# A change to a kernel

A Trainium2 kernel in Tile for eight cores. Each change is traced through the code before it is run; then its result is given, and at the end why.

## The inputs

From the reference program:

~~~python
D_MODEL = 1024
BATCH = 1
SEQ = 512
DEPTH = 2
EXPAND = 2
BRANCH = EXPAND * D_MODEL
N_HEADS = 16
QK_HALF = 64
V_DIM = 2 * QK_HALF
QK_WIDTH = N_HEADS * 2 * QK_HALF
N_MIXERS = 2
CHUNK = 128
SGU_GROUPS = 16
SGU_GROUP_DIM = BRANCH // SGU_GROUPS
N_BUCKETS = 32
MAX_DISTANCE = 128
Q_BLOCK = 128
EPS = 1e-6
N_ATTN = (DEPTH + 1) // 2
N_SGU = DEPTH // 2
kernel_name = "hybrid_diffattn_chunked_sgu"
_drawn_inputs = setup_float32
def setup_float32(seed: int = 0) -> dict:
    key = jax.random.key(0)
    ks = jax.random.split(key, 17)
    f32 = jnp.float32
    n = lambda k, shape, s: jax.random.normal(k, shape, f32) * s
    return {
        "x": n(ks[0], (BATCH, SEQ, D_MODEL), 1.0),
        "rel_bias": n(ks[1], (N_BUCKETS, N_HEADS), 0.5),
        "attn_norm": 1.0 + n(ks[2], (N_ATTN, D_MODEL), 0.02),
        "attn_w_in": n(ks[3], (N_ATTN, D_MODEL, 2 * QK_WIDTH + 2 * BRANCH), D_MODEL ** -0.5),
        "attn_lam_q1": n(ks[4], (N_ATTN, QK_HALF), 0.1),
        "attn_lam_k1": n(ks[5], (N_ATTN, QK_HALF), 0.1),
        "attn_lam_q2": n(ks[6], (N_ATTN, QK_HALF), 0.1),
        "attn_lam_k2": n(ks[7], (N_ATTN, QK_HALF), 0.1),
        "attn_subln": 1.0 + n(ks[8], (N_ATTN, V_DIM), 0.02),
        "attn_w_out": n(ks[9], (N_ATTN, BRANCH, D_MODEL), BRANCH ** -0.5),
        "sgu_norm": 1.0 + n(ks[10], (N_SGU, D_MODEL), 0.02),
        "sgu_w_in": n(ks[11], (N_SGU, D_MODEL, 3 * BRANCH), D_MODEL ** -0.5),
        "sgu_v_norm": 1.0 + n(ks[12], (N_SGU, BRANCH), 0.02),
        "sgu_w_s": n(ks[13], (N_SGU, SGU_GROUPS, CHUNK, CHUNK), CHUNK ** -0.5),
        "sgu_b_s": 1.0 + n(ks[14], (N_SGU, SGU_GROUPS, CHUNK), 0.02),
        "sgu_w_out": n(ks[15], (N_SGU, BRANCH, D_MODEL), BRANCH ** -0.5),
        "final_norm": 1.0 + n(ks[16], (D_MODEL,), 0.02),
    }
def setup_float32(seed=0):
    import zlib
    import numpy as np
    out = dict(_drawn_inputs(seed))
    spreads = {}
    factors = {'attn_lam_k1': 3.421,
     'attn_lam_q2': 3.625,
     'attn_subln': 5.257,
     'sgu_norm': 3.438,
     'sgu_v_norm': 8.0,
     'sgu_b_s': 6.214,
     'final_norm': 2.856}
    for name, (base, spread) in spreads.items():
        noise = np.random.default_rng([zlib.crc32(name.encode()), seed]).standard_normal(out[name].shape)
        drawn = base * np.exp(spread * noise) if base else spread * noise
        out[name] = __import__('jax').numpy.asarray(drawn.astype(out[name].dtype))
    for name, factor in factors.items():
        out[name] = (out[name] * factor).astype(out[name].dtype)
    return out
def setup_inputs():
    return {k: jnp.asarray(v).astype(jnp.bfloat16) for k, v in setup_float32(0).items()}
~~~

## The kernel

This version passes the check below.

~~~python
import math
import numpy as np
import concourse.bass as bass
from concourse import mybir
from concourse.libnrt import PhysicalAddress, get_dma_mask_from_physical, logical_to_physical_core_id
AF = mybir.ActivationFunctionType
OP = mybir.AluOpType
AX = mybir.AxisListType
BF = mybir.dt.bfloat16
F32 = mybir.dt.float32
CORE = ("core_a", "core_b", "hbm")
ALL = [list(range(8))]
EPS = 1e-6
def input_shard_spec():
    return {
        "rel_bias": (None, CORE),
        "sgu_v_norm": (None, CORE),
        "sgu_w_s": (None, CORE, None, None),
        "sgu_b_s": (None, CORE, None),
    }
def _bucket(n):
    if n < 16:
        return n
    big = 16 + int(np.float32(np.log(np.float32(n) / np.float32(16))) / np.float32(math.log(8.0)) * np.float32(16))
    return min(big, 31)
def kernel(tc, ins, outs):
    nc = tc.nc
    V, S, G, T, SP = nc.vector, nc.scalar, nc.gpsimd, nc.tensor, nc.sync
    import ml_dtypes
    cst = np.zeros((128, 384), np.float32)
    cst[:, 0:128] = np.eye(128)
    cst[:, 128:256] = np.eye(128)[::-1]
    cst[:, 256:384] = np.triu(np.ones((128, 128)))
    oh = np.zeros((33, 640), np.float32)
    for j in range(640):
        n = 511 - j
        if n >= 0:
            oh[_bucket(n), j] = 1.0
        else:
            oh[32, j] = 1.0
    cst_d = nc.inline_tensor(cst.astype(ml_dtypes.bfloat16), name="cst_tab")
    oh_d = nc.inline_tensor(oh.astype(ml_dtypes.bfloat16), name="oh_tab")
    rb_d = nc.dram_tensor("rb_scratch", [2, 640], BF)
    I32 = mybir.dt.int32
    lam_init = 0.8 - 0.6 * math.exp(0.0)
    with tc.sbuf_pool(name="sb", bufs=1) as sb, tc.sbuf_pool(name="wk", bufs=3) as wk, \
         tc.psum_pool(name="ps", bufs=8) as psp:
        def t(name, shape, dt=BF):
            return sb.tile(shape, dt, name=name)
        def ps(name, shape, dt=F32, tag="P"):
            return psp.tile(shape, dt, name=name, tag=tag, bufs={"P": 3, "S": 3, "O": 2}[tag])
        yA = [t(f"yA{h}", [128, 8, 64]) for h in range(2)]
        hA = [t(f"hA{i}", [128, 2, 8, 64]) for i in range(4)]
        vss = t("vss", [128, 8, 4], F32)
        R2 = t("R2", [128, 8, 64])
        zA = [t(f"zA{h}", [128, 8, 64]) for h in range(2)]
        fin_all = t("fin_all", [64, 8, 1024])
        shared = [*yA, *hA, R2, vss, *zA, fin_all]
        with tc.collective(replica_groups=ALL, shared_outs=[s[:] for s in shared], sems=14) as cc, \
                tc.manual_schedule():
            sem = iter(cc.sems)
            def a2a(dst, src):
                s = next(sem)
                inc = cc.remote_dma_broadcast_einops(dst[:], src, remote_sem=s, rearrange="R p (S f) -> S p R f")
                cc.wait_inc(s, inc, acquire=[dst[:]])
            def ag(dst, src, pat="R p f -> S p R f"):
                s = next(sem)
                inc = cc.remote_dma_broadcast_einops(dst[:], src, remote_sem=s, repeat=pat)
                cc.wait_inc(s, inc, acquire=[dst[:]])
            def after(d, other):
                tc.add_manual_dep(d.ins, other.ins.name, mybir.DependencyInfo(
                    mybir.DependencyClass.Sync, mybir.DependencyReason.DATA), reason="keep the link free")
            xs = sb.tile([128, 4, 1024], BF, name="xs", tag="xs")
            C = t("C", [128, 384])
            ident, Jm, triT = C[:, 0:128], C[:, 128:256], C[:, 256:384]
            ohs = t("ohs", [33, 640])
            tab = t("tab", [33, 2])
            grow = t("grow", [27, 128])
            lv = t("lv", [1, 4, 64])
            warmt = t("warmt", [128, 128])
            jkt = t("jkt", [128, 1024])
            dex = t("dex", [128, 1], F32)
            dsq = t("dsq", [128, 1], F32)
            V.memset(warmt[:], 0.0)
            V.memset(tab[32:33, :], -1e30)
            Gx = t("Gx", [128, 1024])
            gsrc = ins["attn_norm"][0:1, :]
            SP.dma_start(out=Gx[:], in_=bass.AP(gsrc.tensor, gsrc.offset, [[0, 128], [1, 1024]]))
            SP.dma_start(out=C[:], in_=cst_d[:])
            for i in range(3):
                (SP if i == 2 else S).dma_start(out=xs[:, i, :], in_=ins["x"][0, i * 128:(i + 1) * 128, :])
            S.activation(dex[:], warmt[:, 0:1], AF.Tanh)
            SP.dma_start(out=ohs[:], in_=oh_d[:])
            SP.dma_start(out=tab[0:32, :], in_=ins["rel_bias"][:, :])
            pid = SP.partition_id()
            for i, nm_ in enumerate(["attn_lam_q1", "attn_lam_q2", "attn_lam_k1", "attn_lam_k2"]):
                G.dma_start(out=lv[:, i, :], in_=ins[nm_][:, :])
            ones = t("ones", [128, 128])
            G.memset(ones[:], 1.0)
            onef = t("onef", [128, 128], F32)
            G.memset(onef[:], 1.0)
            epst = t("epst", [128, 1], F32)
            G.memset(epst[:], EPS)
            exps = t("exps", [128, 4, 4], F32)
            for i, e in enumerate((-0.5, 0.5, -1.0, -2.0)):
                G.memset(exps[:, i, :], e)
            ptmp = t("ptmp", [128, 4], F32)
            bsr = t("bsr", [128, 256])
            G.memset(bsr[:], 0.0)
            halfs = t("halfs", [128, 128])
            G.memset(halfs[:], 0.5)
            def gpow(out, in_, add, e):
                p, n = in_.shape[0], in_.shape[1]
                if add is not None:
                    G.tensor_scalar(ptmp[0:p, 0:n], in_, add, None, OP.add)
                    in_ = ptmp[0:p, 0:n]
                G.tensor_tensor(out, in_, exps[0:p, (-0.5, 0.5, -1.0, -2.0).index(e), 0:n], OP.pow)
            wi = ins["attn_w_in"][0].rearrange("(k p) (s c) -> p k s c", p=128, c=256)
            w = sb.tile([128, 4, 8, 256], BF, name="w", tag="w")
            def load_w(s, a, b):
                return SP.dma_start(out=w[:, s, a:b, :], in_=wi[:, a:b, bass.ds(pid + 8 * s, 1), :])
            wl = [load_w(0, 0, 4), load_w(0, 4, 8)]
            SP.dma_start(out=xs[:, 3, :], in_=ins["x"][0, 384:512, :])
            for s_ in range(1, 4):
                for a_ in (0, 4):
                    wl.append(load_w(s_, a_, a_ + 4))
                    if s_ > 1 or a_:
                        after(wl[-1], wl[-3])
            def warm(n):
                wt_ = ps("warm", [128, 128])
                for _ in range(n):
                    T.matmul(wt_[:], warmt[:], warmt[:], start=True, stop=True)
            warm(34)
            rsb = t("rsb", [2, 640])
            gc = t("gc", [128, 27], F32)
            Gb = t("Gb", [128, 2, 512])
            hT = t("hT", [128, 8, 512])
            hG = t("hG", [128, 8, 512])
            ss = t("ss", [128, 4], F32)
            jkv = t("jkv", [128, 1024])
            rs = t("rs", [128, 4], F32)
            dR = t("dR", [128, 4, 128], F32)
            tps = {}
            def xg_(i):
                return hT[:, 2 * i:2 * i + 2, :].rearrange("p k f -> p (k f)")
            def gmul(i):
                V.tensor_tensor(xg_(i), xs[:, i, :], Gx[:], OP.mult)
            def square(i):
                S.activation(jkt[:], xs[:, i, :], AF.Square, scale=1.0 / 32, accum_out=ss[:, i:i + 1])
            def turn(i):
                for hf in range(2):
                    tps[i, hf] = tp = ps("tp", [128, 4, 128], BF, tag="PS"[hf])
                    for k in range(4):
                        T.transpose(tp[:, k, :], xg_(i)[:, (hf * 4 + k) * 128:(hf * 4 + k + 1) * 128], ident)
            def turned(i, hf):
                dst = hG[:, hf * 4:hf * 4 + 4, i * 128:(i + 1) * 128]
                if hf == 0 or i == 3:
                    V.tensor_copy(dst, tps[i, hf][:])
                else:
                    S.activation(dst, tps[i, hf][:], AF.Copy)
            def rstd(a, b):
                gpow(rs[:, a:b], ss[:, a:b], EPS, -0.5)
                for i in range(a, b):
                    V.tensor_scalar(dR[:, i, :], ident, rs[:, i:i + 1], None, OP.mult)
            square(0)
            gmul(0)
            turn(0)
            gmul(1)
            turned(0, 0)
            turned(0, 1)
            turn(1)
            gmul(2)
            turned(1, 0)
            turned(1, 1)
            V.tensor_tensor_reduce(jkv[:], xs[:, 1, :], xs[:, 1, :], 1.0 / 1024, 0.0, OP.mult, OP.add, ss[:, 1:2])
            qT = [t(f"qT{h}", [128, 512]) for h in range(2)]
            kT = [t(f"kT{h}", [128, 512]) for h in range(2)]
            vs = t("vs", [128, 4, 256])
            sg = t("sg", [128, 4, 256])
            R = t("R", [128, 512], F32)
            pq = [ps("pj", [128, 512]) for h in range(2)]
            def qproj(r, kh):
                for h in range(2):
                    for k in range(kh * 4, kh * 4 + 4):
                        T.matmul(pq[h][:, r:r + 256], w[:, 0, k, h * 128:(h + 1) * 128], hG[:, k, r:r + 256],
                                 start=(k == 0), stop=(k == 7))
            def kproj(h):
                pj = ps("pj", [128, 512])
                for k in range(8):
                    T.matmul(pj[:], w[:, 1, k, h * 128:(h + 1) * 128], hG[:, k, :], start=(k == 0), stop=(k == 7))
                return pj
            def qe(h):
                V.scalar_tensor_tensor(qT[h][:], pq[h][:], 0.125, R[:], OP.mult, OP.mult)
            def ke(h, pj):
                V.tensor_tensor(kT[h][:], pj[:], R[:], OP.mult)
            pvs = {}
            def proj_n(s_, b):
                pvs[s_, b] = pj = ps("pjv", [128, 256])
                for k in range(8):
                    T.matmul(pj[:], hG[:, k, b * 128:(b + 1) * 128], w[:, s_, k, :], start=(k == 0), stop=(k == 7))
            def v_(b):
                S.activation(vs[:, b, :], pvs[2, b][:], AF.Copy, scale=rs[:, b:b + 1])
            def gate(b):
                th = wk.tile([128, 256], F32, name="th", bufs=2)
                S.activation(th[:], pvs[3, b][:], AF.Tanh, scale=hrs[:, b:b + 1])
                V.scalar_tensor_tensor(sg[:, b, :], th[:], 1.0, pvs[3, b][:], OP.add, OP.mult)
            nm = t("nm", [128, 2, 4, 2], F32)
            ll = t("ll", [128, 2, 4, 2], F32)
            rl = t("rl", [128, 2, 4], F32)
            sps_, Ps, sSs, dgs, pts, aTs, ops = {}, {}, {}, {}, {}, {}, {}
            def SC(h, i):
                n = (i + 1) * 128
                for f in range(2):
                    sps_[h, i, f] = sp = ps("sp", [128, 512], tag="S")
                    lo, hi = 64 * f, 64 * f + 64
                    T.matmul(sp[:, 0:n], qT[h][lo:hi, i * 128:(i + 1) * 128], kT[h][lo:hi, 0:n], start=True, stop=True)
            def MX(h, i):
                n = (i + 1) * 128
                for f in range(2):
                    sSs[h, i, f] = sS = wk.tile([128, 512], F32, name="sS", bufs=4)
                    V.tensor_tensor_reduce(sS[:, 0:n], sps_[h, i, f][:, 0:n], Gb[:, h, 512 - n:512], -1.0, 3e38,
                                           OP.add, OP.min, nm[:, h, i, f:f + 1])
            def EX(h, i):
                n = (i + 1) * 128
                Ps[h, i] = P = wk.tile([128, 2, n], BF, name=f"P{i}", bufs=2)
                for f in range(2):
                    S.activation(P[:, f, 0:n], sSs[h, i, f][:, 0:n], AF.Exp, scale=-1.0, bias=nm[:, h, i, f:f + 1],
                                 accum_out=ll[:, h, i, f:f + 1])
            def CF(h, i, eng):
                l1, l2 = ll[:, h, i, 0:1], ll[:, h, i, 1:2]
                dgs[h, i] = dg = wk.tile([128, 128], BF, name="dg", bufs=4)
                V.reciprocal(rl[:, h, i:i + 1], l2)
                eng.tensor_scalar(dg[:], idn[:], rl[:, h, i:i + 1], l1, OP.mult, OP.mult)
            def PT(h, i):
                P, dg = Ps[h, i], dgs[h, i]
                pts[h, i] = pt = ps("pt", [128, 512], tag="S" if (h, i) == (1, 2) else "P")
                for j in range(i + 1):
                    T.matmul(pt[:, j * 128:(j + 1) * 128], P[:, 0, j * 128:(j + 1) * 128], ident, start=True, stop=False)
                    T.matmul(pt[:, j * 128:(j + 1) * 128], P[:, 1, j * 128:(j + 1) * 128], dg[:], start=False, stop=True)
            def EV(h, i, eng):
                n = (i + 1) * 128
                aTs[h, i] = aT = wk.tile([128, 512], BF, name="aT", bufs=4)
                if eng is S:
                    S.activation(aT[:, 0:n], pts[h, i][:, 0:n], AF.Copy)
                else:
                    V.tensor_copy(aT[:, 0:n], pts[h, i][:, 0:n])
            def PT10():
                pts[1, 1] = pt = ps("pt", [128, 512])
                for i, c in ((1, 0), (0, 256)):
                    P, dg = Ps[1, i], dgs[1, i]
                    for j in range(i + 1):
                        o = pt[:, c + j * 128:c + j * 128 + 128]
                        T.matmul(o, P[:, 0, j * 128:(j + 1) * 128], ident, start=True, stop=False)
                        T.matmul(o, P[:, 1, j * 128:(j + 1) * 128], dg[:], start=False, stop=True)
            def EV10():
                aT = wk.tile([128, 512], BF, name="aT", bufs=4)
                V.tensor_copy(aT[:, 0:384], pts[1, 1][:, 0:384])
                aTs[1, 1], aTs[1, 0] = aT[:, 0:256], aT[:, 256:384]
            def AV(h, i):
                ot = ps("o", [128, 128], tag="S" if (h, i) in ((0, 0), (1, 3), (1, 0)) else "O")
                ops[h, i] = o = ot[:]
                for j in range(i + 1):
                    T.matmul(o, aTs[h, i][:, j * 128:(j + 1) * 128], vs[:, j, h * 128:(h + 1) * 128],
                             start=(j == 0), stop=(j == i))
            def bias1(h):
                l1 = ll[:, h, :, 0]
                V.tensor_tensor(B1[:, h, :], l1, l1, OP.mult)
                V.tensor_tensor(B1[:, h, :], B1[:, h, :], ems[:], OP.mult)
            def SQ(h, i):
                S.activation(jkt[:, 0:128], ops[h, i], AF.Square, scale=sms[:, i:i + 1], accum_out=oss[:, h, i:i + 1])
            def RS(h, a, b, eng):
                eng.tensor_tensor(orr[:, h, a:b], oss[:, h, a:b], B1[:, h, a:b], OP.add)
                gpow(orr[:, h, a:b], orr[:, h, a:b], None, -0.5)
            oss = t("oss", [128, 2, 4], F32)
            orr = t("orr", [128, 2, 4], F32)
            B1 = t("B1", [128, 2, 4], F32)
            yT = [t(f"yT{h}", [128, 512]) for h in range(2)]
            ys = {}
            def Y(h, i):
                y = wk.tile([128, 128], BF, name="y", bufs=4)
                V.scalar_tensor_tensor(y[:], ops[h, i], orr[:, h, i:i + 1],
                                       sg[:, i, h * 128:(h + 1) * 128], OP.mult, OP.mult)
                ys[h, i] = y
            def YT(h, i, eng):
                yp = ps("yp", [128, 256], BF)
                for j in range(2):
                    T.transpose(yp[:, j * 128:j * 128 + 128], ys[h, i + j][:], ident)
                out = yT[h][:, i * 128:i * 128 + 256]
                if eng is S:
                    return S.activation(out, yp[:], AF.Copy, scale=gsub[:])
                return V.tensor_scalar(out, yp[:], gsub[:], None, OP.mult)
            qproj(0, 0)
            turn(2)
            turned(2, 0)
            gmul(3)
            square(2)
            turned(2, 1)
            for a, b in ((0, 512), (512, 640)):
                rp = ps("rp", [2, 512], tag="O")
                T.matmul(rp[:, 0:b - a], tab[:, :], ohs[:, a:b], start=True, stop=True)
                S.activation(rsb[:, a:b], rp[:, 0:b - a], AF.Copy)
            for h in range(2):
                src = rsb[h:h + 1, :]
                G.dma_start(out=Gb[:, h, :], in_=bass.AP(src.tensor, src.offset + 127, [list(src.ap[0]), [-1, 128], [1, 512]]))
            turn(3)
            turned(3, 0)
            turned(3, 1)
            square(3)
            qproj(0, 1)
            rstd(0, 3)
            Rp = ps("Rp", [128, 512], tag="S")
            Rq = ps("Rq", [128, 128], tag="O")
            qproj(256, 0)
            rstd(3, 4)
            qproj(256, 1)
            for i in range(3):
                T.matmul(Rp[:, i * 128:(i + 1) * 128], onef[:], dR[:, i, :], start=True, stop=True)
            S.activation(R[:, 0:384], Rp[:, 0:384], AF.Copy)
            T.matmul(Rq[:], onef[:], dR[:, 3, :], start=True, stop=True)
            S.activation(R[:, 384:512], Rq[:], AF.Copy)
            for a, b, nm_ in ((8, 16, "sgu_norm"), (25, 27, "sgu_v_norm")):
                SP.dma_start(out=grow[a:b, :], in_=ins[nm_][0].rearrange("(k p) -> k p", p=128))
            SP.dma_start(out=grow[16:24, :], in_=ins["final_norm"].rearrange("(k p) -> k p", p=128))
            SP.dma_start(out=grow[24:25, :], in_=ins["attn_subln"][:, :])
            lp = t("lp", [1, 2, 64], F32)
            V.tensor_tensor(lp[:], lv[:, 0:2, :], lv[:, 2:4, :], OP.mult)
            ls = t("ls", [1, 2], F32)
            V.tensor_reduce(ls[:], lp[:], AX.X, OP.add)
            le = t("le", [1, 2], F32)
            S.activation(le[:], ls[:], AF.Exp)
            nl1 = t("nl1", [1, 1], F32)
            G.tensor_tensor(nl1[:], le[:, 1:2], le[:, 0:1], OP.subtract)
            G.tensor_scalar(nl1[:], nl1[:], -lam_init, None, OP.add)
            hrs = t("hrs", [128, 4], F32)
            G.tensor_scalar(hrs[:], rs[:], 0.5, None, OP.mult)
            ms = t("ms", [128, 4], F32)
            G.tensor_scalar(ms[:], ss[:], EPS, 1.0 / 128, OP.add, OP.mult)
            ems = t("ems", [128, 4], F32)
            G.tensor_scalar(ems[:], ms[:], 128 * EPS, None, OP.mult)
            sms = t("sms", [128, 4], F32)
            gpow(sms[:], ms[:], None, 0.5)
            for r in range(1, 6):
                G.memset(fin_all[:, r, :], 0.0)
            qe(0)
            pk0 = kproj(0)
            ke(0, pk0)
            qe(1)
            proj_n(2, 0)
            SC(0, 3)
            v_(0)
            MX(0, 3)
            EX(0, 3)
            nlp = ps("nlp", [128, 1], tag="O")
            T.matmul(nlp[:], onef[0:1, :], nl1[:], start=True, stop=True)
            pk1 = kproj(1)
            SC(0, 2)
            nlam = t("nlam", [128, 1], F32)
            V.tensor_copy(nlam[:], nlp[:])
            idn = t("idn", [128, 128], F32)
            V.tensor_scalar(idn[:], ident, nlam[:], None, OP.mult)
            MX(0, 2)
            EX(0, 2)
            proj_n(2, 1)
            SC(0, 1)
            CF(0, 3, G)
            ke(1, pk1)
            MX(0, 1)
            v_(1)
            EX(0, 1)
            proj_n(2, 2)
            SC(0, 0)
            PT(0, 3)
            v_(2)
            CF(0, 2, G)
            MX(0, 0)
            EV(0, 3, S)
            EX(0, 0)
            proj_n(2, 3)
            for r in range(6, 8):
                G.memset(fin_all[:, r, :], 0.0)
            SC(1, 3)
            PT(0, 2)
            CF(0, 1, G)
            MX(1, 3)
            EV(0, 2, V)
            v_(3)
            EX(1, 3)
            gp2 = ps("gps2", [128, 27], BF, tag="O")
            T.transpose(gp2[:], grow[:], ident[0:27, 0:27])
            V.tensor_copy(gc[:, 8:27], gp2[:, 8:27])
            gsub = t("gsub", [128, 1], F32)
            G.tensor_scalar(gsub[:], gc[:, 24:25], 0.5 * (1.0 - lam_init), None, OP.mult)
            proj_n(3, 3)
            AV(0, 3)
            SC(1, 2)
            PT(0, 1)
            CF(0, 0, G)
            bias1(0)
            MX(1, 2)
            EV(0, 1, V)
            gate(3)
            SQ(0, 3)
            RS(0, 3, 4, G)
            EX(1, 2)
            proj_n(3, 2)
            AV(0, 2)
            SC(1, 1)
            PT(0, 0)
            CF(1, 3, G)
            MX(1, 1)
            Y(0, 3)
            EV(0, 0, V)
            gate(2)
            SQ(0, 2)
            RS(0, 2, 3, G)
            EX(1, 1)
            proj_n(3, 1)
            AV(0, 1)
            SC(1, 0)
            AV(0, 0)
            CF(1, 2, G)
            MX(1, 0)
            Y(0, 2)
            SQ(0, 1)
            SQ(0, 0)
            PT(1, 3)
            RS(0, 0, 2, G)
            CF(1, 1, G)
            EV(1, 3, V)
            gate(1)
            EX(1, 0)
            proj_n(3, 0)
            PT(1, 2)
            CF(1, 0, G)
            AV(1, 3)
            Y(0, 1)
            gate(0)
            EV(1, 2, S)
            YTa = YT(0, 2, S)
            PT10()
            Y(0, 0)
            AV(1, 2)
            SQ(1, 3)
            yt0 = YT(0, 0, S)
            a2a(yA[0], yT[0][:])
            EV10()
            bias1(1)
            SQ(1, 2)
            RS(1, 2, 4, V)
            AV(1, 1)
            AV(1, 0)
            SQ(1, 1)
            SQ(1, 0)
            RS(1, 0, 2, V)
            xm = t("xm", [64, 1024])
            SP.dma_start(out=xm[:], in_=ins["x"][0].rearrange("(r p) d -> p r d", p=64)[:, bass.ds(pid, 1), :])
            woh = [t(f"wo{h}", [128, 8, 1024]) for h in range(2)]
            wod = ins["attn_w_out"][0].rearrange("(r h p) d -> p r h d", p=128, h=2)
            bulk = []
            def blk(out, in_, gate_on=None, free=False):
                d = SP.dma_start(out=out, in_=in_)
                if gate_on is None and free:
                    pass
                elif len(bulk) >= 2:
                    after(d, bulk[-2])
                if gate_on is not None:
                    after(d, gate_on)
                bulk.append(d)
            for h in range(2):
                for q in range(4):
                    blk(woh[h][:, q * 2:q * 2 + 2, :], wod[:, q * 2:q * 2 + 2, h, :], free=True)
            wsr = t("wsr", [128, 2, 128])
            SP.dma_start(out=wsr[:], in_=ins["sgu_w_s"][0].rearrange("g t s -> t g s"))
            SP.dma_start(out=bsr[0:1, :], in_=ins["sgu_b_s"][:, :, :].rearrange("o g t -> o (g t)"))
            GV = t("GV", [128, 256])
            vsrc = ins["sgu_v_norm"][0:1, :]
            SP.dma_start(out=GV[:], in_=bass.AP(vsrc.tensor, vsrc.offset, [[0, 128], [1, 256]]))
            si = ins["sgu_w_in"][0].rearrange("(k p) (s c) -> p k s c", p=128, c=256)
            w2 = t("w2", [128, 3, 8, 256])
            for s in (1, 2, 0):
                blk(w2[:, s, :, :], si[:, :, bass.ds(pid + 8 * s, 1), :], free=True)
            wph = [t("wp0", [128, 8, 1024]), sb.tile([128, 8, 1024], BF, name="wp1", tag="w")]
            wpd = ins["sgu_w_out"][0].rearrange("(r h p) d -> p r h d", p=128, h=2)
            def wpq(q, gate_on=None):
                blk(wph[q // 4][:, q % 4 * 2:q % 4 * 2 + 2, :], wpd[:, q % 4 * 2:q % 4 * 2 + 2, q // 4, :], gate_on)
            wpq(0, yt0)
            def outproj(wt, act, h, evac, parts=2, then={}):
                m = 8 // parts
                for hf in range(parts):
                    acc = ps("acc", [128, m * 64])
                    for o in range(m):
                        oc = hf * m + o
                        for r in range(8):
                            T.matmul(acc[:, o * 64:(o + 1) * 64], wt[h][:, r, oc * 128:(oc + 1) * 128], act[:, r, :],
                                     start=(r == 0), stop=(r == 7))
                    evac(hf, acc)
                    if hf in then:
                        then[hf]()
            xT = t("xT", [128, 512])
            xp = ps("xp", [128, 512], BF)
            for k in range(8):
                T.transpose(xp[:, k * 64:(k + 1) * 64], xm[:, k * 128:(k + 1) * 128], ident[0:64, 0:64])
            S.activation(xT[:], xp[:], AF.Copy)
            wT = t("wT", [128, 2, 128])
            wtp = ps("wtp", [128, 2, 128], BF)
            for g in range(2):
                T.transpose(wtp[:, g, :], wsr[:, g, :], ident)
            V.tensor_tensor(wT[:], wtp[:], triT.unsqueeze(1).broadcast_to([128, 2, 128]), OP.mult)
            Gs = t("Gs", [128, 8, 64])
            Gf = t("Gf", [128, 8, 64])
            X3 = sb.tile([128, 4, 512], F32, name="X3", tag="xs")
            x1p, x1, xg = X3[:, 0, :], X3[:, 1, :], X3[:, 2, :]
            def half(x, hf):
                return x[:, hf * 256:hf * 256 + 256]
            def qtr(x, q):
                return x[:, q * 128:q * 128 + 128]
            def ev0(hf, acc):
                V.tensor_tensor(qtr(x1p, hf), acc[:], qtr(xT, hf), OP.add)
            def tail1a():
                Y(1, 3)
                Y(1, 2)
                YT(1, 2, S)
            def tail1b():
                Y(1, 1)
                Y(1, 0)
                yt1 = YT(1, 0, V)
                a2a(yA[1], yT[1][:])
                wpq(1, yt1)
            outproj(woh, yA[0], 0, ev0, 4, {0: tail1a, 2: tail1b})
            V.tensor_copy(Gs[:], gc[:, 8:16].unsqueeze(2).broadcast_to([128, 8, 64]))
            V.tensor_copy(Gf[:], gc[:, 16:24].unsqueeze(2).broadcast_to([128, 8, 64]))
            Gsf, Gff = Gs[:].rearrange("p k f -> p (k f)"), Gf[:].rearrange("p k f -> p (k f)")
            sq = t("sq", [128, 512])
            S.activation(dsq[:], onef[:, 0:1], AF.Sqrt)
            h2 = t("h2", [128, 8, 64])
            h2f = h2[:].rearrange("p k f -> p (k f)")
            def ev1(q, acc):
                V.tensor_tensor(qtr(x1, q), acc[:], qtr(x1p, q), OP.add)
                V.tensor_tensor(qtr(h2f, q), qtr(x1, q), qtr(Gsf, q), OP.mult)
                S.activation(qtr(sq, q), qtr(x1, q), AF.Square)
                ag(hA[q], h2[:, q * 2:q * 2 + 2, :], "R p k f -> S p k R f")
            outproj(woh, yA[1], 1, ev1, 4)
            sps = ps("sps", [128, 64], tag="O")
            for k in range(8):
                T.matmul(sps[:], ones[:], sq[:, k * 64:(k + 1) * 64], start=(k == 0), stop=(k == 7))
            r1f = t("r1f", [128, 64], F32)
            S.activation(r1f[:], sps[:], AF.Sqrt, scale=1.0 / 1024, bias=epst[:])
            r1g = t("r1g", [128, 64])
            with nc.allow_low_precision("row scale of a bf16 operand"):
                V.reciprocal(r1g[:], r1f[:])
            ag(R2, r1g[:])
            S.activation(dex[:], r1f[:, 0:1], AF.Tanh)
            R2f = R2[:].rearrange("p r f -> p (r f)")
            def hsl(k, r0, r1):
                return hA[k // 2][:, k % 2, r0:r1, :].rearrange("p r f -> p (r f)")
            vr = t("vr", [128, 4, 256])
            vsum = t("vsum", [128, 4], F32)
            vps = [ps("vp", [128, 256], tag="PPPS"[b]) for b in range(4)]
            arrived = None
            e2 = t("e2", [128, 4], F32)
            for k0 in range(0, 8, 2):
                if k0 == 6:
                    rsn = ps("rsn", [128, 4], tag="O")
                    for b in range(4):
                        T.matmul(rsn[:, b:b + 1], R2f[0:1, b * 128:(b + 1) * 128], ones[0:1, 0:1], start=True, stop=True)
                    S.activation(e2[:], rsn[:], AF.Copy)
                    gpow(e2[:], e2[:], None, -2.0)
                    G.tensor_scalar(e2[:], e2[:], 4 * EPS, None, OP.mult)
                for b in range(4):
                    for k in range(k0, k0 + 2):
                        mm = T.matmul(vps[b][:], hsl(k, 2 * b, 2 * b + 2), w2[:, 1, k, :], start=(k == 0), stop=(k == 7))
                        if k0 == 2 and arrived is None:
                            arrived = mm
            hN = hT
            for i in range(4):
                V.tensor_tensor(hN[:, 2 * i:2 * i + 2, :], hA[i][:].rearrange("p k r f -> p k (r f)"),
                                R2f.unsqueeze(1).broadcast_to([128, 2, 512]), OP.mult)
            for b in range(4):
                S.activation(jkt[:, 0:256], vps[b][:], AF.Square, accum_out=vsum[:, b:b + 1])
                V.tensor_tensor(vr[:, b, :], vps[b][:], GV[:], OP.mult)
            ag(vss, vsum[:])
            wpq(2, arrived)
            for q in range(3, 8):
                wpq(q)
            zT = [t(f"zT{g}", [128, 512]) for g in range(2)]
            def gate2(g, finish=True):
                gp = ps("gp", [128, 512], tag="O")
                for k in range(8):
                    T.matmul(gp[:], w2[:, 2, k, g * 128:(g + 1) * 128], hN[:, k, :], start=(k == 0), stop=(k == 7))
                th = wk.tile([128, 512], F32, name="th2", tag="sS", bufs=4)
                S.activation(th[:], gp[:], AF.Tanh, scale=0.5)
                return gate2m((th, gp)) if finish else (th, gp)
            def gate2m(tg):
                m = wk.tile([128, 512], BF, name="mm", bufs=2)
                V.scalar_tensor_tensor(m[:], tg[0][:], 1.0, tg[1][:], OP.add, OP.mult)
                return m
            def u_(g, evac):
                for hf in range(2):
                    up = ps("up", [128, 256], tag="S")
                    for k in range(8):
                        T.matmul(up[:], w2[:, 0, k, g * 128:(g + 1) * 128], hN[:, k, hf * 256:hf * 256 + 256],
                                 start=(k == 0), stop=(k == 7))
                    evac(hf, up)
            def mix(g):
                yp = ps("yps", [128, 4, 128])
                for b in range(4):
                    T.matmul(yp[:, b, :], halfs[:], bsr[:, g * 128:(g + 1) * 128], start=True, stop=False)
                    T.matmul(yp[:, b, :], vr[:, b, g * 128:(g + 1) * 128], wT[:, g, :], start=False, stop=True)
                return yp[:].rearrange("p b f -> p (b f)")
            tg = gate2(0, False)
            vst = t("vst", [128, 4], F32)
            V.tensor_reduce(vst[:], vss[:].rearrange("p r b -> p b r"), AX.X, OP.add)
            vrs = t("vrs", [128, 4], F32)
            V.scalar_tensor_tensor(vst[:], vst[:], 4.0 / 2048, e2[:], OP.mult, OP.add)
            gpow(vrs[:], vst[:], None, -0.5)
            mA = gate2m(tg)
            for b in range(4):
                V.tensor_scalar(vr[:, b, :], vr[:, b, :], vrs[:, b:b + 1], None, OP.mult)
            um = t("um", [128, 512])
            u_(0, lambda hf, up: V.tensor_tensor(half(um, hf), up[:], half(mA, hf), OP.mult))
            yb0 = mix(0)
            V.tensor_tensor(zT[0][:], yb0, um[:], OP.mult)
            a2a(zA[0], zT[0][:])
            yb1 = mix(1)
            mB = gate2(1)
            ym = t("ym", [128, 512])
            V.tensor_tensor(ym[:], yb1, mB[:], OP.mult)
            u_(1, lambda hf, up: V.tensor_tensor(half(zT[1], hf), up[:], half(ym, hf), OP.mult))
            a2a(zA[1], zT[1][:])
            x2p = x1p
            x2 = xg
            sq2, x2g = sq, t("x2g", [128, 512])
            outproj(wph, zA[0], 0, lambda hf, acc: V.tensor_tensor(half(x2p, hf), acc[:], half(x1, hf), OP.add))
            S.activation(dsq[:], onef[:, 0:1], AF.Sqrt)
            def ev3(q, acc):
                V.tensor_tensor(qtr(x2, q), acc[:], qtr(x2p, q), OP.add)
                S.activation(qtr(sq2, q), qtr(x2, q), AF.Square)
                V.tensor_tensor(qtr(x2g, q), qtr(x2, q), qtr(Gff, q), OP.mult)
            outproj(wph, zA[1], 1, ev3, 4)
            sp2 = ps("sp2", [64, 1])
            fps = []
            for hf in range(2):
                fp = ps("fp", [64, 512], BF)
                fps.append(fp)
                for k in range(4):
                    kk = hf * 4 + k
                    T.transpose(fp[:, k * 128:(k + 1) * 128], x2g[:, kk * 64:(kk + 1) * 64], ident)
                for k in range(4):
                    kk = hf * 4 + k
                    T.matmul(sp2[:], sq2[:, kk * 64:(kk + 1) * 64], ones[:, 0:1], start=(kk == 0), stop=(kk == 7))
            m3 = t("m3", [64, 1], F32)
            S.activation(m3[:], sp2[:], AF.Sqrt, scale=1.0 / 1024, bias=epst[0:64, :])
            r3 = t("r3", [64, 1], F32)
            V.reciprocal(r3[:], m3[:])
            fin = fin_all[:, 0, :]
            order = (0, 2, 1, 3)
            for c in order:
                src, dst = fps[c // 2][:, c % 2 * 256:c % 2 * 256 + 256], fin[:, c * 256:c * 256 + 256]
                if c // 2:
                    S.activation(dst, src, AF.Copy, scale=r3[:])
                else:
                    V.tensor_scalar(dst, src, r3[:], None, OP.mult)
            s_ = [next(sem) for _ in range(4)]
            for arm in tc.SwitchCoreId([mybir.EngineType.Pool], n=128):
                rank = arm.logical % 8
                phys = [logical_to_physical_core_id(arm.logical - rank + r, arm.node_id_4) for r in range(8)]
                masks = [get_dma_mask_from_physical(p, phys[0]) for p in phys]
                for c in order:
                    cs = slice(c * 256, c * 256 + 256)
                    if rank == 0:
                        cc.wait_inc(s_[c], sum(bin(m).count("1") for m in masks[1:]), acquire=[fin_all[:, 1:8, cs]])
                    else:
                        pa = PhysicalAddress.from_phys(phys[0], node_id=arm.node_id_4)
                        cc.remote_dma(fin_all[:, rank, cs], fin[:, cs], remote_sem=s_[c],
                                      pid=pa.pnc, routing_id=pa.rid, dma_engine_mask=masks[rank])
            for c in order:
                cs = slice(c * 256, c * 256 + 256)
                SP.dma_start(out=outs[0][0].rearrange("(r p) d -> p r d", p=64)[:, :, cs], in_=fin_all[:, :, cs])
~~~

## The check

Each version is built for the chip and then run in the instruction-level simulator with its race detector on. The run must end, and the outputs must be finite and agree with the reference within bounds. A version can fail by a data race, a semaphore race, a deadlock, NaN or inf, wrong values, a read of memory that it has not written, or a refusal by the build. The simulator fills memory that was never written with NaN and refuses most reads of bytes that still belong to an earlier tile. Tile gives a tile its slot at its first write; tiles of one tag take their slots in the order in which the code first writes them, while other ready work may be reordered; a deadlock over slots is found when the kernel is built. The race detector takes semaphore waits and drains, with what follows from them, as order. Queue order serves between TensorE's matmuls and transposes, except in the row-tile case below; on another engine it does not order a compute instruction's write after an earlier compute instruction's read, whatever the distance. It also counts as data races, when nothing orders them, two engines on one PSUM bank and 32-partition quadrant, reads included; two matmuls from different row tiles of one tiling mode into one bank and quadrant; and two Pool instructions in which different Q7 cores both read or both write the same 16 partitions, the cores being counted from each operand's start partition. A wait on an engine's compute instruction covers its earlier compute instructions. Most reads of SBUF or PSUM bytes last written under another tensor's name are refused, padding included.

## Change 1, to the kernel above

~~~diff
--- before.py
+++ after.py
@@ -282,7 +282,7 @@
                                        sg[:, i, h * 128:(h + 1) * 128], OP.mult, OP.mult)
                 ys[h, i] = y
             def YT(h, i, eng):
-                yp = ps("yp", [128, 256], BF)
+                yp = ps("yp", [128, 256], BF, tag="PS"[h])
                 for j in range(2):
                     T.transpose(yp[:, j * 128:j * 128 + 128], ys[h, i + j][:], ident)
                 out = yT[h][:, i * 128:i * 128 + 256]
@@ -438,19 +438,19 @@
             EV(1, 2, S)
             YTa = YT(0, 2, S)
             PT10()
+            bias1(1)
+            AV(1, 2)
+            EV10()
+            SQ(1, 3)
+            SQ(1, 2)
             Y(0, 0)
-            AV(1, 2)
-            SQ(1, 3)
-            yt0 = YT(0, 0, S)
-            a2a(yA[0], yT[0][:])
-            EV10()
-            bias1(1)
-            SQ(1, 2)
-            RS(1, 2, 4, V)
             AV(1, 1)
             AV(1, 0)
+            RS(1, 2, 4, V)
             SQ(1, 1)
             SQ(1, 0)
+            yt0 = YT(0, 0, V)
+            a2a(yA[0], yT[0][:])
             RS(1, 0, 2, V)
             xm = t("xm", [64, 1024])
             SP.dma_start(out=xm[:], in_=ins["x"][0].rearrange("(r p) d -> p r d", p=64)[:, bass.ds(pid, 1), :])
@@ -516,17 +516,16 @@
                 return x[:, q * 128:q * 128 + 128]
             def ev0(hf, acc):
                 V.tensor_tensor(qtr(x1p, hf), acc[:], qtr(xT, hf), OP.add)
-            def tail1a():
-                Y(1, 3)
-                Y(1, 2)
+            Y(1, 3)
+            Y(1, 2)
+            Y(1, 1)
+            Y(1, 0)
+            def tail1():
                 YT(1, 2, S)
-            def tail1b():
-                Y(1, 1)
-                Y(1, 0)
                 yt1 = YT(1, 0, V)
                 a2a(yA[1], yT[1][:])
                 wpq(1, yt1)
-            outproj(woh, yA[0], 0, ev0, 4, {0: tail1a, 2: tail1b})
+            outproj(woh, yA[0], 0, ev0, 4, {1: tail1})
             V.tensor_copy(Gs[:], gc[:, 8:16].unsqueeze(2).broadcast_to([128, 8, 64]))
             V.tensor_copy(Gf[:], gc[:, 16:24].unsqueeze(2).broadcast_to([128, 8, 64]))
             Gsf, Gff = Gs[:].rearrange("p k f -> p (k f)"), Gf[:].rearrange("p k f -> p (k f)")
@@ -540,17 +539,18 @@
                 S.activation(qtr(sq, q), qtr(x1, q), AF.Square)
                 ag(hA[q], h2[:, q * 2:q * 2 + 2, :], "R p k f -> S p k R f")
             outproj(woh, yA[1], 1, ev1, 4)
-            sps = ps("sps", [128, 64], tag="O")
-            for k in range(8):
-                T.matmul(sps[:], ones[:], sq[:, k * 64:(k + 1) * 64], start=(k == 0), stop=(k == 7))
-            r1f = t("r1f", [128, 64], F32)
-            S.activation(r1f[:], sps[:], AF.Sqrt, scale=1.0 / 1024, bias=epst[:])
-            r1g = t("r1g", [128, 64])
-            with nc.allow_low_precision("row scale of a bf16 operand"):
-                V.reciprocal(r1g[:], r1f[:])
-            ag(R2, r1g[:])
-            S.activation(dex[:], r1f[:, 0:1], AF.Tanh)
             R2f = R2[:].rearrange("p r f -> p (r f)")
+            def row_scale():
+                sps = ps("sps", [128, 64], tag="O")
+                for k in range(8):
+                    T.matmul(sps[:], ones[:], sq[:, k * 64:(k + 1) * 64], start=(k == 0), stop=(k == 7))
+                r1f = t("r1f", [128, 64], F32)
+                S.activation(r1f[:], sps[:], AF.Sqrt, scale=1.0 / 1024, bias=epst[:])
+                r1g = t("r1g", [128, 64])
+                with nc.allow_low_precision("row scale of a bf16 operand"):
+                    V.reciprocal(r1g[:], r1f[:])
+                ag(R2, r1g[:])
+                S.activation(dex[:], r1f[:, 0:1], AF.Tanh)
             def hsl(k, r0, r1):
                 return hA[k // 2][:, k % 2, r0:r1, :].rearrange("p r f -> p (r f)")
             vr = t("vr", [128, 4, 256])
@@ -559,18 +559,19 @@
             arrived = None
             e2 = t("e2", [128, 4], F32)
             for k0 in range(0, 8, 2):
-                if k0 == 6:
-                    rsn = ps("rsn", [128, 4], tag="O")
-                    for b in range(4):
-                        T.matmul(rsn[:, b:b + 1], R2f[0:1, b * 128:(b + 1) * 128], ones[0:1, 0:1], start=True, stop=True)
-                    S.activation(e2[:], rsn[:], AF.Copy)
-                    gpow(e2[:], e2[:], None, -2.0)
-                    G.tensor_scalar(e2[:], e2[:], 4 * EPS, None, OP.mult)
+                if k0 == 2:
+                    row_scale()
                 for b in range(4):
                     for k in range(k0, k0 + 2):
                         mm = T.matmul(vps[b][:], hsl(k, 2 * b, 2 * b + 2), w2[:, 1, k, :], start=(k == 0), stop=(k == 7))
                         if k0 == 2 and arrived is None:
                             arrived = mm
+                rsn = ps("rsn", [128, 4], tag="O")
+                for b in range(4):
+                    T.matmul(rsn[:, b:b + 1], R2f[0:1, b * 128:(b + 1) * 128], ones[0:1, 0:1], start=True, stop=True)
+                S.activation(e2[:], rsn[:], AF.Copy)
+                gpow(e2[:], e2[:], None, -2.0)
+                G.tensor_scalar(e2[:], e2[:], 4 * EPS, None, OP.mult)
             hN = hT
             for i in range(4):
                 V.tensor_tensor(hN[:, 2 * i:2 * i + 2, :], hA[i][:].rearrange("p k r f -> p k (r f)"),
@@ -618,11 +619,12 @@
                 V.tensor_scalar(vr[:, b, :], vr[:, b, :], vrs[:, b:b + 1], None, OP.mult)
             um = t("um", [128, 512])
             u_(0, lambda hf, up: V.tensor_tensor(half(um, hf), up[:], half(mA, hf), OP.mult))
+            tg = gate2(1, False)
             yb0 = mix(0)
             V.tensor_tensor(zT[0][:], yb0, um[:], OP.mult)
             a2a(zA[0], zT[0][:])
+            mB = gate2m(tg)
             yb1 = mix(1)
-            mB = gate2(1)
             ym = t("ym", [128, 512])
             V.tensor_tensor(ym[:], yb1, mB[:], OP.mult)
             u_(1, lambda hf, up: V.tensor_tensor(half(zT[1], hf), up[:], half(ym, hf), OP.mult))
~~~

### Trace

1. The diff in order.
 - YT's `yp` gets tag "P" for h=0 and "S" for h=1 (3 slots each).
 - In the attention tail, `bias1(1)`, `AV(1, 2)`, `EV10()` and the SQ calls move ahead of `Y(0, 0)`. `YT(0, 0, V)` and `a2a(yA[0], ...)` move after the SQ calls. Tags O, S and P are touched.
 - The four `Y(1, *)` calls leave the callbacks and stand before `outproj`. A single `tail1` runs at part 1.
 - The row scale code becomes `row_scale()`, touching an O slot, `r1f`, `r1g`, R2 and one collective semaphore. It is called at `k0 == 2`.
 - The `rsn` block loses its `if k0 == 6:`. It touches an O slot, R2f, `e2` and `ptmp`.
 - `gate2(1, False)` moves before `mix(0)`, and its `gate2m` comes after the zA[0] send.

2. Hunk one: does the S tag for h=1 starve? The late S tiles in code order are sp(1,0,0), sp(1,0,1), AV(0,0), PT(1,2), AV(1,3), AV(1,0), then yp(1,2) and yp(1,0).
 - PT(1,2) and AV(1,3) take the slots of the two sp tiles, which `MX(1, 0)` reads earlier in the code.
 - AV(1,0) takes the slot of PT(1,2). Its last reader `EV(1, 2, S)` stands before `AV(1, 1)`.
 - yp(1,2) takes AV(0,0)'s slot, last read by `Y(0, 0)`.
 - yp(1,0) takes AV(1,3)'s slot, whose last reader is `Y(1, 3)`, now before `outproj`.
 No cycle appears.

3. Hunk two: are all values made before use?
 - `bias1(1)` reads `ll[:, 1, :, 0]`. Its last column comes from `EX(1, 0)`, which stands before `proj_n(3, 0)`.
 - `SQ(1, 2)` reads the output of `AV(1, 2)`, two calls earlier.
 - `RS(1, 2, 4, V)` reads `oss` columns 2 and 3, written by SQ(1,2) and SQ(1,3).
 - `AV(1, 1)` needs `aTs[1, 1]`, set by `EV10()`, which now stands earlier.
 - O slots: AV(1,2) takes AV(0,2)'s slot, freed by `Y(0, 2)`. AV(1,1) takes AV(0,1)'s, freed by `Y(0, 1)`.
 - `YT(0, 0, V)` reads ys[0,0] and ys[0,1], both written. Its P slot follows `PT10`, evacuated by `EV10`.
 - The V form returns the instruction, so `wpq(0, yt0)` still gets a gate.
 This hunk holds.

4. Hunk three: the four Y calls precede `outproj`, whose callback at hf=1 transposes them. `wk` tag "y" has four slots. The tiles y(1,3), (1,2), (1,1), (1,0) replace y(0,3), (0,2), (0,1), (0,0), all read by YT(0,2) and YT(0,0) earlier. All eight `sg` slices are written by the gates. The callback runs after part 1's evacuation, so P has room.

5. Hunk four: which trip writes R2 and which trip reads it? The call is
 `if k0 == 2:` / `row_scale()`
 and the read is
 `T.matmul(rsn[:, b:b + 1], R2f[0:1, b * 128:(b + 1) * 128], ones[0:1, 0:1], ...)`,
 indented sixteen columns, level with `for b in range(4):` in the body of `for k0 in range(0, 8, 2)`. It is therefore in the loop, not after it.
 - Trip k0=0: `row_scale` is not called. Eight matmuls run over hA[0], then `rsn` is created and four matmuls read partition 0 of R2, 512 bf16 values in all.
 - Trip k0=2: `row_scale()` runs, with `ag(R2, r1g[:])` and its `cc.wait_inc(s, inc, acquire=[dst[:]])`. Then come the vps matmuls and a second read of R2.
 - Trip k0=6: a fourth read. e2 then holds proper values, as the passing code had.

6. Has anything written R2 before trip k0=0? R2 is made by `R2 = t("R2", [128, 8, 64])` and listed in `shared`. No memset touches it. Its only writer is the broadcast in `ag(R2, r1g[:])`, now traced after the first read. Listing it in `shared_outs` stores no value. No wait for that broadcast stands before the first `rsn` matmul, because the only acquire of R2 is in the same `ag`.

7. Could a peer's broadcast land early and supply the bytes? On each core TensorE takes its own k0=0 work, the rsn matmuls included, before the `sps` matmuls of `row_scale`; the Trainium skill's TensorE page says matmuls start and complete in program order. A peer's R2 value follows its sps matmuls, Sqrt and reciprocal. A slow core could be reached early by some peers, but all eight slices are needed. Its own slice is sent only after its own sps matmuls, which follow its own read, so that slice is unwritten on every schedule. For core r the columns 64r to 64r+63 are read in one of the four matmuls with nothing written there.

8. What follows from that read? The result goes to PSUM, through `S.activation(e2[:], rsn[:], AF.Copy)`, and into `gpow`. Trip k0=6 replaces e2, so the output might not carry the NaN; the read itself is still of memory never written. A second fault lies beside it: a peer's write into R2 is ordered against nothing on this core's k0=0 read, a remote write-after-read race. That one depends on the peers' writes coming later, while the uninitialised read comes first.

9. The remaining places, briefly.
 - O slots alternate rsn, sps, rsn, rsn, rsn; each is read by ScalarE before reuse, so no cycle.
 - In every trip e2 is written by S, then G, under tracked dependences.
 - Semaphores: `next(sem)` is still drawn once by `row_scale`, so the count is unchanged.
 - `gate2(1, False)` takes an O slot after gate2(0)'s tile, and `gate2m` reads it before any later need. The `mm` tag has two slots for mA and mB. `mix(0)` uses P. This hunk closes.

10. Ranking. The certain fault is the trip k0=0 read of R2 before `row_scale` is ever called; the core's own slice is unwritten on every schedule. The remote race is second, and NaN in e2 is a consequence of the first. The forecast is a stop on a read of memory that was never written.

Verdict before the run: it reads memory that it has not written, or goes out of bounds (chance of passing: 3 in 100).

### Result

The version read memory that it had not written, or went out of bounds.

~~~text
concourse.bass_interp.WorkerFailure: Worker process crashed during simulation: 1 (exit code 1), 2 (exit code 1), 3 (exit code 1), 5 (exit code 1), 7 (exit code 1)
Worker 1 raised RuntimeError: Attempt to read data for sbuf tensor R2_110 (id: 13) accessed memory that's uninitialized
(The other workers' errors are in this exception's `raised`, and on stderr.)
~~~

## Trying a fix

Steps 5 and 6 found it: worker 1's "R2_110" is R2, read by the `rsn` matmuls in trip k0=0. The five listed workers are 1, 2, 3, 5 and 7. The block must run once, after `row_scale()`; dedenting it puts it after the loop.

~~~diff
--- before.py
+++ after.py
@@ -567,10 +567,10 @@
                         if k0 == 2 and arrived is None:
                             arrived = mm
-                rsn = ps("rsn", [128, 4], tag="O")
-                for b in range(4):
-                    T.matmul(rsn[:, b:b + 1], R2f[0:1, b * 128:(b + 1) * 128], ones[0:1, 0:1], start=True, stop=True)
-                S.activation(e2[:], rsn[:], AF.Copy)
-                gpow(e2[:], e2[:], None, -2.0)
-                G.tensor_scalar(e2[:], e2[:], 4 * EPS, None, OP.mult)
+            rsn = ps("rsn", [128, 4], tag="O")
+            for b in range(4):
+                T.matmul(rsn[:, b:b + 1], R2f[0:1, b * 128:(b + 1) * 128], ones[0:1, 0:1], start=True, stop=True)
+            S.activation(e2[:], rsn[:], AF.Copy)
+            gpow(e2[:], e2[:], None, -2.0)
+            G.tensor_scalar(e2[:], e2[:], 4 * EPS, None, OP.mult)
             hN = hT
             for i in range(4):
~~~

The single `rsn` block now follows `ag(R2, r1g[:])`, so its matmuls wait for all eight slices, and no read of R2 precedes the peers' writes. That also removes the remote race. Here tag O holds one `sps` and one `rsn` tile, each read by ScalarE before the gate tiles need its slot. `e2` is still written before `vst` uses it. The remaining risk is a fault later in the change that the early stop hid. Chance of passing: 90 in 100.

The patched version passed the check.

The patched version passed, so with one `rsn` block after the loop the reported read of R2 is gone. It was not run on a chip. The patch cures the fault: the read now follows the acquire, and no order beyond that is added. It gives up only the `rsn` work inside the trips and keeps `row_scale()` at `k0 == 2`. By the code, `if k0 == 6:` would also put the read after the acquire. That the block "must run once" is stricter than the rule: only its run in trip k0=0 stands before the acquire.

## Why change 1 failed

The deciding rule is the check's: memory that a plain matmul reads must be written before it is read. An acquire in `ag` holds later accesses of its buffer; it could not hold a read traced before it. Before the change, `ag(R2, r1g[:])` stood ahead of the whole loop, and the `if k0 == 6:` guard kept the read to one trip.

On a chip (not run) the code shows checker only: trip 0 would read leftover bytes into `e2`, trip k0=6 rewrites `e2` from acquired R2, and nothing reads `e2` between except the block itself.

The trace in hindsight. Steps 5 to 7 decided it, and their counts of trips, matmuls and values hold. False in step 1: "`e2` and `ptmp`", because `gpow(e2[:], e2[:], None, -2.0)` has add None and skips `ptmp`. Also step 1: "the SQ calls move ahead of `Y(0, 0)`"; two of four do, while SQ(1, 1) and SQ(1, 0) follow it. False in step 3: "two calls earlier"; `AV(1, 2)` stands three calls before `SQ(1, 2)`, with `EV10()` and `SQ(1, 3)` between them. Beside the point in step 3: "Its P slot follows `PT10`"; with three P slots, yp(0,0) takes the slot of the `proj_n(3, 0)` tile, last read by `gate(0)`. Beside the point in step 4: "so P has room"; for h=1 the tag is "PS"[1], S, as step 2 had it. False in step 5: "indented sixteen columns" for the `T.matmul` line, which stands at twenty; its own `for b` line and `rsn = ps(...)` stand at sixteen, so the read is in the loop all the same. The second fault in step 8, a peer's write against trip 0's read, is not reported by the message; the patched version lacks it, as its read follows the acquire.

To carry over. When a guarded block loses its `if` but keeps its place in a loop, run the first trip and check that the collective filling each buffer it reads is issued and acquired before that read, not on a later trip.
